# A change to a kernel

A Trainium2 kernel in Tile. Each change is traced through the code before it is run; then its result is given, and at the end why.

## The inputs

From the reference program:

~~~python
D_MODEL = 1024
BATCH = 1
SEQ = 1024
DEPTH = 1
D_RG = D_MODEL
RG_BLOCK_W = 256
RG_BLOCKS = D_RG // RG_BLOCK_W
CONV_W = 4
RG_C = 8.0
HG_EXPAND = 128
HG_HEADS = D_MODEL // HG_EXPAND
HG_DK = HG_EXPAND
HG_DV = D_MODEL // HG_HEADS
HG_CHUNK = 32
F_MIN = 1e-30
D_FF = 4 * D_MODEL
NORM_EPS = 1e-6
SPLIT_SIZES = (D_RG, D_RG, HG_HEADS * HG_DK, HG_HEADS * HG_DK, HG_HEADS * HG_DV, HG_HEADS * HG_DV, D_MODEL, D_MODEL)
D_IN = sum(SPLIT_SIZES)
SPLIT_POINTS = tuple(np.cumsum(SPLIT_SIZES)[:-1].tolist())
kernel_name = 'hybrid_rglru_hgrn2_gated_trunk'
_drawn_inputs = setup_inputs
def setup_inputs(seed: int = 0) -> dict:
    key = jax.random.key(seed)
    ks = jax.random.split(key, 20)
    f32 = jnp.float32
    nrm = lambda k, shape, scale: jax.random.normal(k, shape, f32) * scale
    a_c = jax.random.uniform(ks[10], (DEPTH, D_RG), f32, minval=0.9, maxval=0.999)
    a0 = a_c ** (1.0 / RG_C)
    lam = jnp.log(a0) - jnp.log1p(-a0)
    return {
        'x': jax.random.normal(ks[0], (BATCH, SEQ, D_MODEL), f32),
        'lb_logits': nrm(ks[1], (DEPTH, HG_HEADS * HG_DK), 0.1),
        'norm_mix': 1.0 + nrm(ks[2], (DEPTH, D_MODEL), 0.02),
        'w_in': nrm(ks[3], (DEPTH, D_MODEL, D_IN), D_MODEL ** -0.5),
        'conv_w': nrm(ks[4], (DEPTH, CONV_W, D_RG), CONV_W ** -0.5),
        'conv_b': nrm(ks[5], (DEPTH, D_RG), 0.02),
        'w_r': nrm(ks[6], (DEPTH, RG_BLOCKS, RG_BLOCK_W, RG_BLOCK_W), RG_BLOCK_W ** -0.5),
        'b_r': nrm(ks[7], (DEPTH, D_RG), 0.02),
        'w_i': nrm(ks[8], (DEPTH, RG_BLOCKS, RG_BLOCK_W, RG_BLOCK_W), RG_BLOCK_W ** -0.5),
        'b_i': nrm(ks[9], (DEPTH, D_RG), 0.02),
        'lam': lam,
        'hg_norm': 1.0 + nrm(ks[11], (DEPTH, HG_DV), 0.02),
        'w_out': nrm(ks[12], (DEPTH, D_MODEL, D_MODEL), D_MODEL ** -0.5),
        'norm_mlp': 1.0 + nrm(ks[13], (DEPTH, D_MODEL), 0.02),
        'w_up': nrm(ks[14], (DEPTH, D_MODEL, D_FF), D_MODEL ** -0.5),
        'w_down': nrm(ks[15], (DEPTH, D_FF, D_MODEL), D_FF ** -0.5),
        'norm_final': 1.0 + nrm(ks[16], (D_MODEL,), 0.02),
    }
def setup_inputs(seed=0):
    import zlib
    import numpy as np
    out = dict(_drawn_inputs(seed))
    spreads = {}
    factors = {'norm_mix': 4.769,
     'b_r': 49.143,
     'b_i': 40.889,
     'hg_norm': 21.941,
     'norm_mlp': 13.672,
     'norm_final': 8.175,
     'conv_b': 4.785}
    for name, (base, spread) in spreads.items():
        noise = np.random.default_rng([zlib.crc32(name.encode()), seed]).standard_normal(out[name].shape)
        drawn = base * np.exp(spread * noise) if base else spread * noise
        out[name] = __import__('jax').numpy.asarray(drawn.astype(out[name].dtype))
    for name, factor in factors.items():
        out[name] = (out[name] * factor).astype(out[name].dtype)
    return out
~~~

## The kernel

This version passes the check below. Parts that the changes do not touch are left out, as marked.

~~~python
from contextlib import ExitStack
import numpy as np
import concourse.bass as bass
import concourse.tile as tile
from concourse import mybir
from concourse._compat import with_exitstack
from concourse.masks import make_identity
F32 = mybir.dt.float32
F32R = mybir.dt.float32r
U8 = mybir.dt.uint8
AF = mybir.ActivationFunctionType
ALU = mybir.AluOpType
PSUM = bass.MemoryType.PSUM
DRAM = bass.MemoryType.DRAM
P = 128
D = 1024
S = 1024
T = 512
NC = S // T
NPAIR = 4
EPS = 1e-6
F_MIN = 1e-30
GELU_C = 0.7978845608028654
GROUPS = {"xa": 0, "ga": 1, "q": 2, "f": 3, "v": 4, "g": 5, "ma": 6, "mb": 7}
ORDER = ("xa", "q", "f", "rg", "g", "mb", "ga", "ma")
N_PAIR_TILES = 15
MIX_TILES = NPAIR * N_PAIR_TILES
OUT_TILES = 8
V_TILES = 4
QUADS = 16
LEVELS = (2, 8)
PV_LB, PV_CB, PV_BR, PV_BI, PV_LAM, PV_CW, PV_HG = 0, 8, 16, 24, 32, 40, 72
PV_N = 73
@with_exitstack
def trunk(ctx: ExitStack, tc: tile.TileContext, x, xt1, wts, mlp, pv, gains, mask_f, mask_u, out):
    nc = tc.nc
    V, A, G, PE = nc.vector, nc.scalar, nc.gpsimd, nc.tensor
    const = ctx.enter_context(tc.tile_pool(name="const", bufs=1))
    wp = ctx.enter_context(tc.tile_pool(name="wp", bufs=1))
    ps = ctx.enter_context(tc.tile_pool(name="ps", bufs=1, space=PSUM))
    dram = ctx.enter_context(tc.tile_pool(name="dram", bufs=1, space=DRAM))
    def opened(name, **how):
        cm = tc.tile_pool(name=name, bufs=1, reuse_waits="tile", **how)
        return cm.__enter__(), lambda: cm.__exit__(None, None, None)
    a2y, close_y = opened("a2y")
    a2h, close_h = opened("a2h")
    def bank(tag, name):
        return ps.tile([P, 512], F32, tag=tag, name=name, bufs={"pj": 4, "sc": 2, "hg": 2}[tag])
    seq = []
    for c in range(NC):
        for p in range(NPAIR):
            if p % 2 == 0:
                at = MIX_TILES + OUT_TILES + p // 2 * V_TILES
                seq += list(range(at, at + V_TILES))
            seq += list(range(p * N_PAIR_TILES, (p + 1) * N_PAIR_TILES))
        seq += list(range(MIX_TILES, MIX_TILES + OUT_TILES))
    seq += [MIX_TILES + i for i in (4, 2, 3)]
    ready, made = {}, [0]
    in_order, pe_order = [True], [False]
    def keep(ins):
        if in_order[0]:
            tc.keep_in_program_order(ins)
        return ins
    def split(src, h, lo, engine=V):
        keep(A.copy(h, src))
        keep(engine.tensor_tensor(out=lo, in0=src, in1=h.bitcast(F32), op=ALU.subtract))
    def raw_tile(name):
        return wp.tile([P, 1024], F32, tag="raw", name=name, bufs=4)
    def load_w(i):
        raw = raw_tile(f"raw{i}")
        nc.sync.dma_start(raw, wts[i])
        return raw
    def split_w(i, raw, engine=V):
        h = wp.tile([P, 1024], F32R, tag="w", name=f"wH{i}", bufs=6)
        lo = wp.tile([P, 1024], F32R, tag="w", name=f"wL{i}", bufs=6)
        with tc.high_priority(400):
            split(raw, h, lo, engine)
        return h, lo
    raws = []
    def fill_w(n, engine=V):
        while made[0] < min(n, len(seq)):
            i = seq[made[0]]
            raw = raws.pop(0) if raws else load_w(i)
            ready[made[0]] = split_w(i, raw, engine)
            made[0] += 1
    def get_w(i, ahead=2):
        fill_w(i + ahead + 1)
        return ready.pop(i)
    used = [0]
    def next_w(more=True, ahead=2):
        used[0] += 1
        return get_w(used[0] - 1, ahead) if more else ready.pop(used[0] - 1)
    def mm3(o, ah, al, bh, bl, first, last, goes_on=False):
        how = {"skip_group_check": True} if goes_on else {}
        for a, b, begin, end in ((ah, bl, first, False), (ah, bh, False, False), (al, bh, False, last)):
            ins = PE.matmul(o, a, b, start=begin, stop=end, **how)
            if in_order[0] or pe_order[0]:
                tc.keep_in_program_order(ins)
    ones = const.tile([P, 2, P], F32, tag="ones", name="ones")
    V.memset(ones[:, 0, :], 1.0)
    A.activation(ones[:, 1, 0:1], ones[:, 0, 0:1], AF.Sqrt)
    gcol = ones[:, 1, 8 : 8 + D // P]
    ident = const.tile([P, P], F32, tag="ident", name="ident")
    make_identity(nc, ident)
    pvt = const.tile([P, PV_N], F32, tag="pvt", name="pvt")
    eps_t = const.tile([P, 1], F32, tag="eps", name="eps_t")
    G.memset(eps_t, EPS)
    mhalf = const.tile([P, 8], F32, tag="mhalf", name="mhalf")
    G.memset(mhalf, -0.5)
    def gain_tile(i):
        g = const.tile([P, D], F32, tag="gain", name=f"gain{i}", bufs=1)
        nc.scalar.dma_start(g, gains[i : i + 1, :].to_broadcast([P, D]))
        return g
    def norm_rows(xt, xn, gain, name):
        r = const.tile([P, 1], F32, tag="rstd", name=f"rstd_{name}", bufs=4)
        keep(A.activation(xn, xt, AF.Square, scale=D**-0.5, accum_out=r))
        keep(V.tensor_scalar(r, r, EPS, None, op0=ALU.add))
        keep(G.tensor_tensor(out=r, in0=r, in1=mhalf[:, 0:1], op=ALU.pow))
        keep(V.scalar_tensor_tensor(xn, xt, r[:, 0:1], gain, op0=ALU.mult, op1=ALU.mult))
    def transposed(xn, dst, tt, name):
        for h in range(2):
            pt = bank("hg", f"xT_{name}_{h}")
            for k in range(4):
                keep(PE.transpose(pt[:, k * P : (k + 1) * P], xn[:, (4 * h + k) * P : (4 * h + k + 1) * P], ident))
            cut = slice(tt * P, (tt + 1) * P)
            split(pt.rearrange("p (k t) -> p k t", k=4), dst[0][h][:, :, cut], dst[1][h][:, :, cut])
    def a2_set(pool, name):
        return [
            [pool.tile([P, 4, T], F32R, tag="a2", name=f"{name}{q}{h}", bufs=4) for h in range(2)] for q in ("H", "L")
        ]
    def kt(set_, k):
        return set_[0][k // 4][:, k % 4, :], set_[1][k // 4][:, k % 4, :]
    xt_cm = tc.tile_pool(name="xt", bufs=2)
    xt_pool = xt_cm.__enter__()
    def tile_x(name):
        return xt_pool.tile([P, D], F32, tag="xt", name=name)
    x2d = [dram.tile([P, D], F32, tag=f"x2_{t}", name=f"x2_{t}") for t in range(8)]
    gain0 = []
    mix = tc.tile_pool(name="mix", bufs=1)
    m = mix.__enter__()
    def mt(tag, name, shape=(P, T), dt=F32, bufs=1):
        return m.tile(list(shape), dt, tag=tag, name=name, bufs=bufs)
    mf = mt("mf", "mf", (P, 64))[:, 0:32]
    mu = mt("mu", "mu", (P, 7, 8, 32), U8)
    def small_inputs():
        nc.sync.dma_start(pvt, pv[:, 0:PV_N])
        nc.sync.dma_start(mf, mask_f)
        mu32 = mt("sn", "mu32", (P, 6, P)).rearrange("p a b -> p (a b)")[:, : 7 * 32]
        mu32 = mu32.rearrange("p (i b t) -> p i b t", i=7, b=1)
        nc.sync.dma_start(mu32, mask_u)
        return mu32
    par = const.tile([P, 8, 8], F32, tag="par", name="par")
    lbl = pvt[:, PV_LB : PV_LB + 8]
    lam = pvt[:, PV_LAM : PV_LAM + 8]
    lb, omlb, sp4 = par[:, 0, :], par[:, 1, :], par[:, 2, :]
    t3, t4, t5, t6 = (par[:, i, :] for i in range(3, 7))
    def parameters():
        tc.keep_in_program_order(V.tensor_tensor(out=t3, in0=lbl, in1=lbl, op=ALU.max))
        V.tensor_tensor(out=t3, in0=lbl, in1=t3, op=ALU.subtract)
        A.activation(t4, t3, AF.Sigmoid, scale=-1.0)
        A.activation(t3, t3, AF.Sigmoid)
        V.reciprocal(t4, t4)
        V.tensor_tensor(out=t3, in0=t3, in1=t4, op=ALU.mult)
        V.reciprocal(t4, t3)
        V.tensor_tensor(out=t3, in0=t3, in1=t4, op=ALU.mult)
        V.tensor_tensor(out=lb, in0=t3, in1=t3, op=ALU.subtract)
        V.tensor_scalar(lb, lb, 0.0, 1.0, op0=ALU.max, op1=ALU.min)
        V.tensor_scalar(omlb, lb, -1.0, 1.0, op0=ALU.mult, op1=ALU.add)
        V.tensor_scalar(t3, lam, -1.0, None, op0=ALU.mult)
        V.tensor_tensor(out=t4, in0=t3, in1=lam, op=ALU.min)
        A.activation(t4, t4, AF.Sigmoid)
        V.tensor_scalar(t5, t4, -1.0, 2.0, op0=ALU.mult, op1=ALU.add)
        V.reciprocal(t5, t5)
        V.tensor_tensor(out=t4, in0=t4, in1=t5, op=ALU.mult)
        V.tensor_tensor(out=t5, in0=t4, in1=t4, op=ALU.mult)
        V.tensor_scalar(t6, t5, 1.0 / 17, 1.0 / 15, op0=ALU.mult, op1=ALU.add)
        for n in (13, 11, 9, 7, 5, 3, 1):
            V.tensor_tensor(out=t6, in0=t6, in1=t5, op=ALU.mult)
            V.tensor_scalar(t6, t6, 1.0 / n, None, op0=ALU.add)
        V.tensor_tensor(out=t6, in0=t6, in1=t4, op=ALU.mult)
        V.tensor_scalar(t3, t3, 0.0, None, op0=ALU.max)
        V.scalar_tensor_tensor(t3, t6, 2.0, t3, op0=ALU.mult, op1=ALU.add)
        V.tensor_scalar(sp4, t3, 4.0, None, op0=ALU.mult)
    xcar = const.tile([P, 8, 3], F32, tag="xcar", name="xcar")
    G.memset(xcar, 0.0)
    hcar = const.tile([P, 8], F32, tag="hcar", name="hcar")
# ... lines 187 to 191 left out
    X_TAGS = ("g1", "g2", "on", "xc")
    turned_in, factors = [], []
    def second_rows():
        r = mt("hssq", "rs1", (P, 8), bufs=2)[:, 0:4]
        factors.append(r)
        for j, tag in enumerate(("xcH", "xcL", "f", "kk")):
            turned_in.append(mt(tag, f"xT1{j}", (P, 2, T)))
        for tt in range(4):
            rows = tile_x(f"x{4 + tt}")
            ins = nc.sync.dma_start(rows, x[(4 + tt) * P : (5 + tt) * P, :])
            if tt < 2:
                tc.keep_in_program_order(ins)
            if tt < 3:
                nc.sync.dma_start(turned_in[tt], xt1[tt])
            A.activation(rows, rows, AF.Square, scale=D**-0.5, accum_out=r[:, tt : tt + 1])
        nc.sync.dma_start(turned_in[3], xt1[3])
    def second_factors():
        diag = mt("rr", "rs1diag")
        r = factors[0]
        tc.keep_in_program_order(V.tensor_scalar(r, r, EPS, None, op0=ALU.add))
        G.tensor_tensor(out=r, in0=r, in1=mhalf[:, 0:4], op=ALU.pow)
        for tt in range(4):
            V.tensor_scalar(diag[:, tt * P : (tt + 1) * P], ident, r[:, tt : tt + 1], None, op0=ALU.mult)
        return diag
    def second_norm(diag):
        dst = a2_set(a2h, "hT1")
        everywhere = bank("hg", "rs1")
        for tt in range(4):
            cut = slice(tt * P, (tt + 1) * P)
            PE.matmul(everywhere[:, cut], ones[:, 0, :], diag[:, cut], start=True, stop=True)
        for j in range(4):
            for k in range(2):
                rows, u = turned_in[j][:, k, :], 2 * j + k
                V.scalar_tensor_tensor(rows, rows, gcol[:, u : u + 1], everywhere, op0=ALU.mult, op1=ALU.mult)
            part = slice(2 * (j % 2), 2 * (j % 2) + 2)
            split(turned_in[j], dst[0][j // 2][:, part, :], dst[1][j // 2][:, part, :])
        hT.append(dst)
    def opening():
        dst = a2_set(a2h, "hT0")
        hT.append(dst)
        nc.scalar.dma_start(gcol, pv[:, PV_N : PV_N + D // P])
        diag = mt("seg", "g0diag", (P, 1536))[:, 0:D]
        xts = [mt(X_TAGS[tt], f"x{tt}", (P, D)) for tt in range(4)]
        for what in ("x0", "w0", "x1", "w1", "w2", "x2", "x3"):
            i = int(what[1])
            if what[0] == "x":
                nc.sync.dma_start(xts[i], x[i * P : (i + 1) * P, :])
            else:
                raws.append(load_w(seq[i]))
        warm = bank("pj", "warm")
        def pace(n):
            for _ in range(n):
                keep(PE.matmul(warm[:, 0:P], ones[:, 0, :], ones[:, 0, :], start=True, stop=True))
        pace(7)
        g = const.tile([P, D], F32, tag="gain", name="gain0", bufs=1)
        gain0.append(g)
        pg = [bank("sc", f"gain_ps{h}") for h in range(2)]
        for h in range(2):
            cols = slice(h * 512, (h + 1) * 512)
            block = lambda a, b: (a.unsqueeze(b)).to_broadcast([P, 4, P])
            d4 = diag[:, cols].rearrange("p (c t) -> p c t", c=4)
            keep(V.tensor_tensor(out=d4, in0=block(ident, 1), in1=block(gcol[:, 4 * h : 4 * h + 4], 2), op=ALU.mult))
            keep(PE.matmul(pg[h], ones[:, 0, :], diag[:, cols], start=True, stop=True))
        halves = [slice(0, 512), slice(512, 1024)]
        xns, rs = {}, {}
        def inverse(tt):
            keep(V.reciprocal(rs[tt], rs[tt]))
        def stats(tt, whole=True):
            xns[tt] = mt("f" if tt % 2 == 0 else "tmp", f"xn0{tt}", (P, D))
            r = rs[tt] = const.tile([P, 1], F32, tag="rstd", name=f"rstd_x0{tt}", bufs=4)
            keep(A.activation(xns[tt], xts[tt], AF.Square, scale=D**-0.5, accum_out=r))
            keep(A.activation(r, r, AF.Sqrt, bias=eps_t))
            if whole:
                inverse(tt)
        def scaled(tt):
            for h in range(2):
                xn, xt = xns[tt][:, halves[h]], xts[tt][:, halves[h]]
                keep(V.scalar_tensor_tensor(xn, xt, rs[tt][:, 0:1], pg[h], op0=ALU.mult, op1=ALU.mult))
        pp = [bank("pj", f"pv_00_{tt}") for tt in range(4)]
        w = []
        def product(tt, j, part):
            for k in (2 * j, 2 * j + 1):
                hh, hl = (a[:, tt * P : (tt + 1) * P] for a in kt(dst, k))
                wh, wl = (a[:, k % 2 * 512 : (k % 2 + 1) * 512] for a in w[j])
                for n, (a, b) in enumerate(((hh, wh), (hl, wh)) if part == "h" else ((hh, wl),)):
                    keep(PE.matmul(pp[tt], a, b, start=(k, n, part) == (0, 0, "h"), stop=False))
        stats(0)
        scaled(0)
        fill_w(1, G)
        stats(1, False)
        transposed(xns[0], dst, 0, "x00")
        inverse(1)
        scaled(1)
        fill_w(2, G)
        fill_w(3)
        w.extend(next_w(False) for _ in range(3))
        for tt in range(4):
            for j, part in ((0, "h"), (0, "l"), (1, "h"), (2, "h")):
                product(tt, j, part)
            if tt < 3:
                transposed(xns[tt + 1], dst, tt + 1, f"x0{tt + 1}")
            if tt < 2:
                stats(tt + 2)
                scaled(tt + 2)
            for j in (1, 2):
                product(tt, j, "l")
        in_order[0] = False
        for h in range(2):
            A.copy(g[:, halves[h]], pg[h])
        return pp
    def project(c, name, at=(), do=None):
        pp = [bank("pj", f"pj_{name}_{s}") for s in range(2)]
        for half in range(2):
            wh, wl = next_w()
            for k in range(4):
                hh, hl = kt(hT[c], 4 * half + k)
                for s in range(2):
                    cols = slice(k * 256 + s * P, k * 256 + (s + 1) * P)
                    mm3(pp[s], wh[:, cols], wl[:, cols], hh, hl, half == 0 and k == 0, half == 1 and k == 3)
                    if 8 * half + 2 * k + s in at:
                        do()
        return pp
    def project_v(c, name, begun):
        v = mt("v", f"v_{name}", (P, 4, 512))
        pp = begun or [bank("pj", f"pv_{name}_{tt}") for tt in range(4)]
        def product(tt, j, w):
            cut = slice(tt * P, (tt + 1) * P)
            for k in (2 * j, 2 * j + 1):
                hh, hl = kt(hT[c], k)
                cols = slice(k % 2 * 512, (k % 2 + 1) * 512)
                mm3(pp[tt], hh[:, cut], hl[:, cut], w[0][:, cols], w[1][:, cols], k == 0, k == 7)
        for j in range(3 if begun else 0, V_TILES):
            w = next_w()
            for tt in range(4):
                product(tt, j, w)
        for tt in range(4):
            A.copy(v[:, tt, :], pp[tt])
        return v
    def conv(c, p, pp):
        xc = mt("xc", f"xc{c}{p}", (P, 2, T))
        for s in range(2):
            u = 2 * p + s
            xp = mt("xp", f"xp{c}{u}", (P, T + 64), bufs=2)
            V.tensor_copy(xp[:, 0:3], xcar[:, u, :])
            A.copy(xp[:, 3 : T + 3], pp[s])
            A.activation(
                xc[:, s, :],
                pp[s],
                AF.Identity,
                bias=pvt[:, PV_CB + u : PV_CB + u + 1],
                scale=pvt[:, PV_CW + 24 + u : PV_CW + 25 + u],
            )
            for j in range(3):
# ... lines 345 to 355 left out
        xl = mt("xcL", f"xcL{c}{p}", (P, 2, T), F32R)
        split(xc, xh, xl)
        return xc, xh, xl
    def rg_lru(c, p, xc, xh, xl):
        wh, wl = next_w()
        hs = mt("h", f"h{c}{p}", (P, 2, T))
        for s in range(2):
            u = 2 * p + s
            pr, pi = bank("pj", f"pr{c}{u}"), bank("pj", f"pi{c}{u}")
            for o, k0 in ((pr, 0), (pi, 2)):
                for k in range(2):
                    cols = slice((k0 + k) * 256 + s * P, (k0 + k) * 256 + (s + 1) * P)
                    mm3(o, wh[:, cols], wl[:, cols], xh[:, k, :], xl[:, k, :], k == 0, k == 1)
            w = mt("rw", f"rw{c}{u}")
            A.activation(w, pr, AF.Sigmoid, bias=pvt[:, PV_BR + u : PV_BR + u + 1])
            A.activation(w, w, AF.Tanh, scale=sp4[:, u : u + 1])
            ig = mt("ri", f"ri{c}{u}")
            A.activation(ig, pi, AF.Sigmoid, bias=pvt[:, PV_BI + u : PV_BI + u + 1])
            V.tensor_scalar(w, w, 0.0, None, op0=ALU.max)
            rec = mt("rr", f"rr{c}{u}")
            V.tensor_scalar(rec, w, 1.0, None, op0=ALU.add)
            V.reciprocal(rec, rec)
            A.activation(w, w, AF.Sqrt)
            V.tensor_tensor(out=ig, in0=ig, in1=xc[:, s, :], op=ALU.mult)
            V.scalar_tensor_tensor(w, w, 2.0, rec, op0=ALU.mult, op1=ALU.mult)
# ... lines 381 to 387 left out
    def q_of(c, p, pp):
        q1 = mt("q1", f"q1{c}{p}", (P, 1792))[:, 0:1536].rearrange("p (a b) -> p a b", b=3)
        sg = mt("tmp", f"sq{c}{p}", (P, 2, T))
        r2 = lambda a: a.rearrange("p (a b) -> p a b", b=2)
        for s in range(2):
            b = slice(256 * s, 256 * s + 256)
            A.activation(sg[:, s, :], pp[s], AF.Sigmoid)
            V.tensor_tensor(out=q1[:, b, 0:2], in0=r2(sg[:, s, :]), in1=r2(pp[s]), op=ALU.mult)
        return q1
    def f_of(c, p, pp):
        ff = mt("f", f"f{c}{p}", (P, 2 * T))
        kk = mt("kk", f"kk{c}{p}", (P, 2 * T))
        for s in range(2):
            u = 2 * p + s
            f, k = ff[:, s * T : (s + 1) * T], kk[:, s * T : (s + 1) * T]
            A.activation(f, pp[s], AF.Sigmoid)
            A.activation(k, pp[s], AF.Sigmoid, scale=-1.0)
            V.tensor_scalar(f, f, omlb[:, u : u + 1], lb[:, u : u + 1], op0=ALU.mult, op1=ALU.add)
            V.tensor_scalar(k, k, omlb[:, u : u + 1], None, op0=ALU.mult)
        V.tensor_scalar(ff, ff, F_MIN, 1.0, op0=ALU.max, op1=ALU.min)
        return ff, kk
    def hgrn(c, p, q1, f, kk, v):
        nm = f"{c}{p}"
        mul = lambda o, a, b: V.tensor_tensor(out=o, in0=a, in1=b, op=ALU.mult)
        mul(q1[:, :, 2], q1[:, :, 1], f[:, 1::2])
        dd = mt("dd", f"dd{nm}", (P, 8, 32))
        kb = mt("kb", f"kb{nm}", (P, 2 * T))
        turn = tc.keep_in_program_order
        def small(o, a, b):
            turn(PE.matmul(o, a, b, start=True, stop=True))
        def blocks(keys, rhs, name):
            pt = bank("sc", f"sc{name}_{nm}")[:, : 8 * 48].rearrange("p (n t) -> p n t", n=8)
            for n in range(8):
                for b in range(4):
                    k = 4 * n + b
                    small(pt[32 * b : 32 * b + 32, n, :], keys[:, 32 * k : 32 * k + 32], rhs(k))
            return pt
        def first_level(pt):
            pt = pt.rearrange("p n (a b) -> p n a b", b=3)
            d2 = dd.rearrange("p n (a b) -> p n a b", b=2)
            mf2 = mf.rearrange("p (a b) -> p a b", b=2).unsqueeze(1)
            mul(d2, pt[:, :, :, 0:2], mf2.to_broadcast([P, 8, 16, 2]))
            V.copy_predicated(dd[:, :, 1::2], mu[:, 0, :, 1::2], pt[:, :, :, 2])
        def level(li, cw, pt):
            pt = pt.rearrange("p n (a x) -> p (n a) x", x=6 * cw)
            dg = dd.rearrange("p n (a x) -> p (n a) x", x=4 * cw)
            for d, a in ((1, 0), (2, 3), (3, 5)):
                w = (4 - d) * cw
                m_ = mu[:, 3 * li + d, :, :].rearrange("p n (a x) -> p (n a) x", x=4 * cw)
                V.copy_predicated(dg[:, :, d * cw :], m_[:, :, d * cw :], pt[:, :, a * cw : a * cw + w])
        seg = mt("seg", f"seg{nm}", (P, 1536))
        f4 = f.rearrange("p (a b c) -> p a b c", b=4, c=2)
        qa = mt("qa", f"qa{nm}", (P, 1792)).rearrange("p (a b c) -> p a b c", b=7, c=2)
        mul(
            qa[:, :, 0:4, :],
            q1.rearrange("p (a b) c -> p a b c", b=4)[:, :, :, 0:3:2],
            f4[:, :, :, 0:1].to_broadcast([P, 128, 4, 2]),
        )
        mul(kb[:, 0::2], kk[:, 0::2], f[:, 1::2])
        A.copy(kb[:, 1::2], kk[:, 1::2])
        t4 = seg[:, 0:512]
        mul(t4, f[:, 0::2], f[:, 1::2])
        qb = mt("q1", f"qb{nm}", (P, 1792)).rearrange("p (a b) -> p a b", b=56)
        off = 512
        def take(n):
            nonlocal off
            off += n
            return seg[:, off - n : off]
# ... lines 456 to 521 left out
        before = t16[:, :, 0:1].unsqueeze(3).to_broadcast([P, 8, 2, 32])
        after = t16[:, :, 1:2].to_broadcast([P, 8, 32])
# ... lines 524 to 556 left out
        def step(s, n):
            kv = pkvs[s][:, n * P : (n + 1) * P]
            at = 4 * s + n
            if c == 0 and n == 0:
                V.tensor_copy(state(s, 1), kv)
            else:
                V.scalar_tensor_tensor(
                    state(s, n + 1), state(s, n), t128[:, at : at + 1], kv, op0=ALU.mult, op1=ALU.add
                )
# ... lines 566 to 597 left out
        rs = mt("hrs", f"hrs{nm}", (P, 8), bufs=2)
        G.tensor_tensor(out=rs, in0=ssq, in1=mhalf, op=ALU.pow)
        mul(on, on, rs.unsqueeze(2).to_broadcast([P, 8, P]))
        return on
    def gates(c, p, h, scores, dst):
        on = []
        def go_on():
            with tc.high_priority(300):
                try:
                    next(scores)
                except StopIteration as end:
                    on.append(end.value)
        next(scores)
        pg = project(c, f"g{c}{p}")
# ... lines 612 to 619 left out
        V.tensor_tensor(out=g2, in0=g2, in1=t, op=ALU.mult)
# ... lines 621 to 629 left out
        V.tensor_scalar(t, t, 0.044715, 1.0, op0=ALU.mult, op1=ALU.add)
        V.tensor_tensor(out=t, in0=t, in1=g1, op=ALU.mult)
        A.activation(t, t, AF.Tanh, scale=GELU_C)
        V.scalar_tensor_tensor(g1, t, 1.0, g1, op0=ALU.add, op1=ALU.mult)
# ... lines 634 to 644 left out
        V.scalar_tensor_tensor(g1, g1, 0.5, h, op0=ALU.mult, op1=ALU.mult)
        for s in range(2):
            V.tensor_tensor(out=t[:, s, :], in0=g1[:, s, :], in1=t[:, s, :], op=ALU.mult)
            V.tensor_tensor(out=t[:, s, :], in0=t[:, s, :], in1=g2[:, s, :], op=ALU.add)
            split(t[:, s, :], *kt(dst, 2 * p + s))
    def out_proj(c, ys, res, done, between=lambda: None):
        for hf in range(2):
            pp = [bank("pj", f"po{c}{hf}{tt}") for tt in range(4)]
# ... lines 653 to 668 left out
    def res0(tt, hf):
        return rows0[tt][:, hf * 512 : (hf + 1) * 512]
    def done0(tt, hf, xs):
        nc.sync.dma_start(x2d[tt][:, hf * 512 : (hf + 1) * 512], xs)
    xnd = [dram.tile([P, D], F32, tag=f"xn_{t}", name=f"xn_{t}") for t in range(4)]
    def early_norm(tt):
        xn = tile_x(f"xna_h{tt}")
        norm_rows(rows0[tt], xn, gain1, f"h{tt}")
        nc.sync.dma_start(xnd[tt], xn)
    sumd = [dram.tile([P, 2, 1024], F32, tag=f"sum{q}", name=f"sum{q}") for q in range(2)]
    def early_sums(q):
        ta, tb = tile_x(f"qa{q}"), tile_x(f"qb{q}")
        nc.sync.dma_start(ta, mlp[q, 0])
        nc.sync.dma_start(tb, mlp[q, 1])
        (a11, a21), (a12, a22) = ((t[:, 0:512], t[:, 512:1024]) for t in (ta, tb))
        V.tensor_tensor(out=a22, in0=a21, in1=a22, op=ALU.add)
        V.tensor_tensor(out=a21, in0=a21, in1=a11, op=ALU.add)
        V.tensor_tensor(out=a11, in0=a22, in1=a11, op=ALU.add)
        V.tensor_tensor(out=a12, in0=a11, in1=a12, op=ALU.add)
        for k, half in ((0, a22), (1, a11), (2, a21), (3, a12)):
            nc.sync.dma_start(sumd[q][:, k // 2, k % 2 * 512 : (k % 2 + 1) * 512], half)
# ... lines 690 to 722 left out
    PLAN = (
# ... lines 724 to 726 left out
    BANK = {"X": "pj", "Y": "sc", "Z": "hg"}
    def combos(b11, b21, b22, b12):
        V.tensor_tensor(out=b11, in0=b11, in1=b12, op=ALU.subtract)
        V.tensor_tensor(out=b12, in0=b22, in1=b12, op=ALU.subtract)
        V.scalar_tensor_tensor(b22, b11, -1.0, b22, op0=ALU.mult, op1=ALU.subtract)
        V.scalar_tensor_tensor(b21, b22, -1.0, b21, op0=ALU.mult, op1=ALU.subtract)
    pad, close_pad = opened("pad", side="right")
    pad.tile([P, 56], F32, tag="pad", name="pad")
    h2p = [opened(f"h2{i}", side="right") for i in range(4)]
    HOME = {"T4": 0, "B22": 0, "T3": 0, "B21": 1, "n2": 2, "t1": 2, "B11": 3}
    n2p, close_n2 = opened("n2")
    hop = {
        o: [h2p[HOME[o]][0].tile([P, 4, T], F32R, tag=o + q, name=f"h2{o}{q}") for q in ("H", "L")]
        for _, _, o in PLAN
        if o != "T4"
    }
    def rows_tile(tag, name):
        return n2p.tile([P, D], F32, tag=tag, name=name)
    x2s, xna, xns = {}, {}, {}
    for tt in (2, 0, 1):
        xna[tt] = rows_tile(f"a{tt}", f"xna{tt}")
    for tt in range(2):
        xns[tt] = rows_tile(f"n{tt}", f"xn_h{4 + tt}")
    for tt in range(2):
        x2s[tt] = rows_tile(f"s{tt}", f"x2s{tt}")
    xna[3] = rows_tile("a3", "xna3")
    for what in ("a0", "a1", "s0", "s1", "a2", "a3"):
        tt = int(what[1])
        if what[0] == "a":
            nc.sync.dma_start(xna[tt], xnd[tt])
        else:
            nc.sync.dma_start(x2s[tt], x[(4 + tt) * P : (5 + tt) * P, :])
    def cut(tt):
        return slice(tt * P, (tt + 1) * P)
    def op_split(src, o, tt, engine=V):
        split(src.rearrange("p (k t) -> p k t", k=4), hop[o][0][:, :, cut(tt)], hop[o][1][:, :, cut(tt)], engine)
    def turned(xn, tag, name, pin):
        for h in range(2):
            pt = bank(tag, f"xT_{name}_{h}")
            for k in range(4):
                t = PE.transpose(pt[:, k * P : (k + 1) * P], xn[:, (4 * h + k) * P : (4 * h + k + 1) * P], ident)
                if pin:
                    tc.keep_in_program_order(t)
            A.copy(xn[:, h * 512 : (h + 1) * 512], pt)
    def early_half(tt):
        turned(xna[tt], "hg", f"h{tt}", True)
        op_split(xna[tt][:, 0:512], "B11", tt)
        op_split(xna[tt][:, 512:1024], "B21", tt)
    sums_of = {}
    def stats(tt, hf):
        cols = slice(hf * 512, (hf + 1) * 512)
        first = tt not in sums_of
        if first:
            sums_of[tt] = const.tile([P, 2], F32, tag="ossq", name=f"ssq_h{4 + tt}", bufs=8)
        r = sums_of[tt]
        xn = xns[tt]
        mine = r[:, 0:1] if first else r[:, 1:2]
        A.activation(xn[:, cols], x2s[tt][:, cols], AF.Square, scale=D**-0.5, accum_out=mine)
        if not first:
            V.tensor_scalar(mine, mine, r[:, 0:1], EPS, op0=ALU.add, op1=ALU.add)
            G.tensor_tensor(out=mine, in0=mine, in1=mhalf[:, 0:1], op=ALU.pow)
            V.scalar_tensor_tensor(xn, x2s[tt], mine, gain1, op0=ALU.mult, op1=ALU.mult)
    def parts(tt):
        return [t[tt][:, h * 512 : (h + 1) * 512] for t in (xna, xns) for h in range(2)]
    def late_rows(tt, tag, pin):
        turned(xns[tt], tag, f"h{4 + tt}", pin)
# ... lines 793 to 813 left out
    for part in range(2):
# ... lines 815 to 822 left out
        done = {(tt, hf): 0 for tt in tts for hf in range(2)}
        def unit(hf, j, rows):
            for tt in rows:
                if (tt, hf) not in pp:
# ... lines 827 to 840 left out
        for i, (hf, j) in enumerate(units):
# ... lines 842 to 845 left out
            if part == 0 and i in (4, 5):
                k = i - 4
                w = h2p[HOME["T4"]][0].tile([P, 2, 1024], F32R, tag="T4" + "HL"[k], name=f"wE{k}")
# ... lines 849 to 871 left out
            if part == 1 and i == 5:
                hop["T4"] = [
                    h2p[HOME["T4"]][0].tile([P, 4, T], F32R, tag="T4" + q, name=f"h2T4{q}") for q in ("H", "L")
# ... lines 875 to 878 left out
    def load_quad(i, raws=raw_tile):
        raw_q[i] = [raws(f"q{i}{h}") for h in range(2)]
        for h in range(2):
            nc.sync.dma_start(raw_q[i][h], mlp[i, h])
    def quad_steps(i, pools, raws=raw_tile):
# ... lines 884 to 898 left out
        def single():
            many = 3 if pools[0] is w1p else 2
            t = pools[0].tile([P, 2, 512], F32R, tag="w1", name=f"wA11{i}", bufs=many)
            split(raw_q[i][0][:, 0:512], t[:, 0, :], t[:, 1, :])
            ops["A11"] = (t[:, 0, :], t[:, 1, :])
        def pair(src, names):
            def go():
                h, lo = (pools[1].tile([P, 1024], F32R, tag="w", name=f"w{names[0]}{i}{q}", bufs=6) for q in "HL")
                split(src(), h, lo)
                for j, o in enumerate(names):
                    cols = slice(j * 512, (j + 1) * 512)
                    ops[o] = (h[:, cols], lo[:, cols])
            return go
        def one(o, t):
            cols = slice(512, 1024) if o == "A22" else slice(0, 512)
            split(raw_q[i][0 if o == "A11" else 1][:, cols], t[:, 0, :], t[:, 1, :])
            ops[o] = (t[:, 0, :], t[:, 1, :])
# ... lines 916 to 923 left out
    work, b_of, bank_of, e_of = {}, {}, {}, {}
    def products(q, step, inside=lambda k: None):
        bk, wo, ho = PLAN[step]
        first = (q, bk) not in bank_of
        if first:
            bank_of[q, bk] = bank(BANK[bk], f"u{bk}{q}")
        o = bank_of[q, bk]
        wh, wl = ops_w[q][wo]
        hh, hl = hop[ho]
        for k in range(4):
            cols = slice(k * P, (k + 1) * P)
            mm3(o, wh[:, cols], wl[:, cols], hh[:, k, :], hl[:, k, :], first and k == 0, k == 3, not first)
            inside(k)
    w_first = [a2y.tile([P, 4, 512], F32R, tag="a2", name=f"wA1{j}", bufs=4) for j in range(2)]
# ... lines 938 to 949 left out
    def last_rows(k):
        if k in (1, 3):
            tt = 2 + k // 2
            nc.sync.dma_start(x2d[4 + tt], x2s[tt])
            late_rows(tt, "sc", True)
# ... lines 955 to 958 left out
    e_first = a2y.tile([P, 4, T], F32, tag="a2", name="e0_01", bufs=4)
    for o in ("t1", "n2", "T3", "B22", "T4"):
        for tt in (2, 3):
# ... lines 962 to 971 left out
    U_GROUPS = (("B11", "B21"), ("B22",), ("t1", "T4"), ("n2", "T3"))
    u_d = {
        (q, g): dram.tile([P, 2 * len(g) * T], F32, tag=f"u{q}{g[0]}", name=f"u{q}{g[0]}")
# ... lines 975 to 978 left out
    def u_tile(pool, q, g, many):
        t = pool.tile([P, 2, len(g), T], F32R, tag=f"u{len(g)}", name=f"u{q}{g[0]}", bufs=many[len(g) - 1])
        u_ops[q].update({o: (t[:, 0, j, :], t[:, 1, j, :]) for j, o in enumerate(g)})
        return t
    def hidden(q, step):
        products(q, step)
        emptied(q, step)
    def emptied(q, step):
        if q not in b_of:
            b_of[q] = up.tile([P, 4, T], F32, tag="b", name=f"b{q}", bufs=2)
        o, b = bank_of[q, PLAN[step][0]], b_of[q]
        if step < 3:
            early = q < 2 and step == 0
            e_of[q, step] = e_first[:, q, :] if early else up.tile([P, T], F32, tag="e", name=f"e{step}_{q}", bufs=4)
# ... lines 993 to 1004 left out
        def made(g, src):
            t = u_tile(pool, q, g, many)
            split(src, t[:, 0], t[:, 1])
            if not keep_it:
                nc.sync.dma_start(u_d[q, g], t.rearrange("p a b c -> p (a b c)").bitcast(F32))
# ... lines 1010 to 1018 left out
    work[1]["one"]("A22", w1p.tile([P, 2, 512], F32R, tag="w1", name="wA22_1", bufs=3))
    for q in range(QUADS):
# ... lines 1021 to 1023 left out
        for step in range(7):
# ... lines 1025 to 1035 left out
            for k in {2: ("sums", "a", "b"), 5: ("c",), 6: ("d",)}.get(step, ()):
                if n > QUADS and k == "d":
                    pair = [wp.tile([P, 1024], F32R, tag="w", name=f"wA22{n}{j}", bufs=6) for j in range(2)]
# ... lines 1039 to 1041 left out
            if n > QUADS and step == 3:
                work[n]["one"]("A12", w1p.tile([P, 2, 512], F32R, tag="w1", name=f"wA12{n}", bufs=3))
        if q < QUADS - 1:
            hidden_ops(q, ust, (1, 3), q == QUADS - 2)
    for _, close in reversed(h2p):
# ... lines 1047 to 1075 left out
    x2 = [(acc0, acc1)[t // 4].tile([P, D], F32, tag="acc", name=f"acc{t}", bufs=4) for t in range(8)]
    def raw_late(name):
        return late_raw.tile([P, 1024], F32, tag="raw", name=name, bufs=4)
    def load_u(q, pool, many):
        u_ops[q] = {}
        for g in U_GROUPS:
            t = u_tile(pool, q, g, many)
            nc.sync.dma_start(t.rearrange("p a b c -> p (a b c)").bitcast(F32), u_d[q, g])
    n_kb = QUADS // 2
    order = [QUADS - 2, QUADS - 1] + list(range(QUADS - 2))
# ... lines 1086 to 1092 left out
    for t in (0, 4, 1, 5, 2, 6, 3, 7):
        nc.scalar.dma_start(x2[t], x2d[t])
    gain2 = gain_tile(2)
    ADDS = (
# ... lines 1097 to 1100 left out
    def finish(t, hf, whole):
        cols = slice(hf * 512, (hf + 1) * 512)
        if t not in ssqs:
            ssqs[t] = const.tile([P, 2], F32, tag="ossq", name=f"ossq{t}", bufs=8)
        mine, other = ssqs[t][:, hf : hf + 1], ssqs[t][:, 1 - hf : 2 - hf]
        junk = raw_tile(f"junk{t}{hf}")
        A.activation(junk[:, 0:512], x2[t][:, cols], AF.Square, accum_out=mine)
        if not whole:
            A.activation(mine, mine, AF.Identity, bias=eps_t, scale=1.0 / D)
            G.tensor_tensor(out=x2[t][:, cols], in0=x2[t][:, cols], in1=gain2[:, cols], op=ALU.mult)
        else:
            A.activation(mine, mine, AF.Sqrt, bias=other, scale=1.0 / D)
            V.reciprocal(mine, mine)
            V.scalar_tensor_tensor(x2[t][:, cols], x2[t][:, cols], mine, gain2[:, cols], op0=ALU.mult, op1=ALU.mult)
            tc.keep_in_program_order(nc.sync.dma_start(out[t * P : (t + 1) * P, cols], x2[t][:, cols]))
            cols = slice((1 - hf) * 512, (2 - hf) * 512)
            A.activation(x2[t][:, cols], x2[t][:, cols], AF.Copy, scale=mine)
            tc.keep_in_program_order(nc.sync.dma_start(out[t * P : (t + 1) * P, cols], x2[t][:, cols]))
    for kb in range(n_kb):
        last = kb + 1 == n_kb
        qs = order[2 * kb : 2 * kb + 2]
        for half in range(2):
# ... lines 1123 to 1130 left out
            for step, (bk, wo, uo), prs in [
                (i, plan, prs) for prs in ([(pr,) for pr in pairs] if alone else [pairs]) for i, plan in enumerate(PLAN)
            ]:
                for pr in prs:
                    first = (bk, pr) not in banks
                    if first:
                        banks[bk, pr] = bank(BANK[bk], f"d{bk}{kb}{pr}")
                    cut = slice(pr * P, (pr + 1) * P)
                    for i, q in enumerate(qs):
                        wh, wl = ops_w[QUADS + q][wo]
                        uh, ul = u_ops[q][uo]
                        in_order[0] = alone
                        mm3(banks[bk, pr], uh[:, cut], ul[:, cut], wh, wl, first and i == 0, i == 1, not first)
                        in_order[0] = False
                for pr in prs:
                    _, ci, cj, op = ADDS[step]
                    dst = x2[pr + 4 * cj][:, ci * 512 : (ci + 1) * 512]
                    V.tensor_tensor(out=dst, in0=dst, in1=banks[bk, pr], op=op)
                    if last and step >= 3:
                        finish(pr + 4 * cj, ci, step >= 5)
# ... lines 1151 to 1158 left out
def _pairs(w):
    n = w.shape[1] // 256
    t = w.reshape(2, 4, P, n, 256).transpose(3, 0, 2, 1, 4)
    return t.reshape(n, 2, P, 1024)
def _weights(w_in, w_r, w_i, w_out):
    tiles = []
    win = _pairs(w_in)
    for p in range(NPAIR):
        for name in ORDER:
            if name == "rg":
                r = np.concatenate([w_r[p].reshape(2, P, 256), w_i[p].reshape(2, P, 256)])
                tiles.append(r.transpose(1, 0, 2).reshape(1, P, 1024))
            else:
                tiles.append(win[GROUPS[name] * 4 + p])
    wo = w_out.reshape(4, 2, P, 2, 512).transpose(3, 0, 2, 1, 4)
    tiles.append(wo.reshape(8, P, 1024))
    at = GROUPS["v"] * 1024
    wv = w_in[:, at : at + 1024].reshape(4, 2, P, 2, 512).transpose(3, 0, 2, 1, 4)
    tiles.append(wv.reshape(8, P, 1024))
    return np.ascontiguousarray(np.concatenate(tiles))
def _mlp_quads(w_up, w_down):
    order = [(0, 0), (1, 0), (0, 1), (1, 1)]
    up = w_up.reshape(2, 4, P, QUADS, 2, P).transpose(3, 4, 0, 2, 1, 5)
    up = np.stack([up[:, i, j].reshape(QUADS, P, 512) for i, j in order], axis=1)
    down = w_down.reshape(QUADS, 2, P, 2, 512).transpose(0, 3, 1, 2, 4)
    down = np.stack([down[:, i, j] for i, j in order], axis=1)
    both = np.concatenate([up, down]).reshape(2 * QUADS, 2, 2, P, 512).transpose(0, 1, 3, 2, 4)
    return np.ascontiguousarray(both.reshape(2 * QUADS, 2, P, 1024))
def _masks():
    s = (np.arange(P) % 32)[:, None]
    t = np.arange(32)[None, :]
    mu = np.zeros((P, 7, 1, 32), np.float32)
    mu[:, 0, 0, :] = (t % 2 == 1) & (s == t - 1)
    for i, c in enumerate(LEVELS):
        for d in (1, 2, 3):
            mu[:, 3 * i + d, 0, :] = (s // (4 * c) == t // (4 * c)) & (s // c == t // c - d)
    return (s == t).astype(np.float32), mu
def kernel(
    x, lb_logits, norm_mix, w_in, conv_w, conv_b, w_r, b_r, w_i, b_i, lam, hg_norm, w_out, norm_mlp, w_up, w_down,
    norm_final,
):
    import concourse.bacc as _bacc
    from concourse.bass_utils import run_bass_kernel_spmd as _run
    asf = lambda a: np.asarray(a)
    wts = _weights(asf(w_in)[0], asf(w_r)[0], asf(w_i)[0], asf(w_out)[0])
    rows = [asf(lb_logits)[0], asf(conv_b)[0], asf(b_r)[0], asf(b_i)[0], asf(lam)[0]] + [asf(conv_w)[0, j] for j in range(4)]
    pv = [r.reshape(8, P) for r in rows] + [asf(hg_norm)[0].reshape(1, P), asf(norm_mix)[0].reshape(8, P)]
    pv = np.concatenate(pv)
    mf, mu = _masks()
    arrays = {
        "x_in": np.ascontiguousarray(asf(x)[0]),
        "xt_in": np.ascontiguousarray(asf(x)[0, T:].T.reshape(4, 2, P, T).transpose(0, 2, 1, 3)),
        "wts_in": wts,
        "mlp_in": _mlp_quads(asf(w_up)[0], asf(w_down)[0]),
        "pv_in": np.ascontiguousarray(pv.T),
        "gains_in": np.ascontiguousarray(np.stack([asf(norm_mix)[0], asf(norm_mlp)[0], asf(norm_final)])),
        "maskf_in": mf,
        "masku_in": mu,
    }
    nc = _bacc.Bacc("TRN2", target_bir_lowering=False, num_devices=1, dynamic_dma_scratch_size=1024)
    args = [nc.dram_tensor(n, a.shape, mybir.dt.from_np(a.dtype), kind="ExternalInput").ap() for n, a in arrays.items()]
    o = nc.dram_tensor("y_out", (S, D), F32, kind="ExternalOutput").ap()
    with tile.TileContext(nc) as tc:
        trunk(tc, *args, o)
    r = _run(nc, [arrays], core_ids=[0])
    return r.results[0]["y_out"].reshape(1, S, D)
~~~

## The check

Each version is built for the chip and then run in the instruction-level simulator with its race detector on. The run must end, and the outputs must be finite and agree with the reference within bounds. A version can fail by a data race, a semaphore race, a deadlock, NaN or inf, wrong values, a read of memory that it has not written, or a refusal by the build. The simulator fills memory that was never written with NaN and refuses most reads of bytes that still belong to an earlier tile. Tile gives a tile its slot at its first write; tiles of one tag take their slots in the order in which the code first writes them, while other ready work may be reordered; a deadlock over slots is found when the kernel is built.

## Change 1, to the kernel above

~~~diff
--- before.py
+++ after.py
@@ -32,7 +32,7 @@
 PV_LB, PV_CB, PV_BR, PV_BI, PV_LAM, PV_CW, PV_HG = 0, 8, 16, 24, 32, 40, 72
 PV_N = 73
 @with_exitstack
-def trunk(ctx: ExitStack, tc: tile.TileContext, x, xt1, wts, mlp, pv, gains, mask_f, mask_u, out):
+def trunk(ctx: ExitStack, tc: tile.TileContext, x, xt0, xt1, wts, mlp, pv, gains, mask_f, mask_u, out):
     nc = tc.nc
     V, A, G, PE = nc.vector, nc.scalar, nc.gpsimd, nc.tensor
     const = ctx.enter_context(tc.tile_pool(name="const", bufs=1))
@@ -117,13 +117,6 @@
         keep(V.tensor_scalar(r, r, EPS, None, op0=ALU.add))
         keep(G.tensor_tensor(out=r, in0=r, in1=mhalf[:, 0:1], op=ALU.pow))
         keep(V.scalar_tensor_tensor(xn, xt, r[:, 0:1], gain, op0=ALU.mult, op1=ALU.mult))
-    def transposed(xn, dst, tt, name):
-        for h in range(2):
-            pt = bank("hg", f"xT_{name}_{h}")
-            for k in range(4):
-                keep(PE.transpose(pt[:, k * P : (k + 1) * P], xn[:, (4 * h + k) * P : (4 * h + k + 1) * P], ident))
-            cut = slice(tt * P, (tt + 1) * P)
-            split(pt.rearrange("p (k t) -> p k t", k=4), dst[0][h][:, :, cut], dst[1][h][:, :, cut])
     def a2_set(pool, name):
         return [
             [pool.tile([P, 4, T], F32R, tag="a2", name=f"{name}{q}{h}", bufs=4) for h in range(2)] for q in ("H", "L")
@@ -135,7 +128,6 @@
     def tile_x(name):
         return xt_pool.tile([P, D], F32, tag="xt", name=name)
     x2d = [dram.tile([P, D], F32, tag=f"x2_{t}", name=f"x2_{t}") for t in range(8)]
-    gain0 = []
     mix = tc.tile_pool(name="mix", bufs=1)
     m = mix.__enter__()
     def mt(tag, name, shape=(P, T), dt=F32, bufs=1):
@@ -230,74 +222,101 @@
         dst = a2_set(a2h, "hT0")
         hT.append(dst)
         nc.scalar.dma_start(gcol, pv[:, PV_N : PV_N + D // P])
-        diag = mt("seg", "g0diag", (P, 1536))[:, 0:D]
-        xts = [mt(X_TAGS[tt], f"x{tt}", (P, D)) for tt in range(4)]
-        for what in ("x0", "w0", "x1", "w1", "w2", "x2", "x3"):
+        cols = [mt(X_TAGS[tt], f"xT0{tt}", (P, 8, P)) for tt in range(4)]
+        rows = [mt(tag, f"x{tt}", (P, D)) for tt, tag in enumerate(("f", "tmp", "kk", "h"))]
+        for what in ("x0", "t0", "w0", "x1", "w1", "t1", "w2", "x2", "t2", "x3", "t3"):
             i = int(what[1])
             if what[0] == "x":
-                nc.sync.dma_start(xts[i], x[i * P : (i + 1) * P, :])
+                nc.sync.dma_start(rows[i], x[i * P : (i + 1) * P, :])
+            elif what[0] == "t":
+                nc.sync.dma_start(cols[i], xt0[i].rearrange("p (k t) -> p k t", k=8))
             else:
                 raws.append(load_w(seq[i]))
         warm = bank("pj", "warm")
+        everywhere = bank("sc", "rs0")
+        diag = mt("seg", "rs0diag", (P, 1536))[:, 0:T]
+        rs = {}
         def pace(n):
             for _ in range(n):
                 keep(PE.matmul(warm[:, 0:P], ones[:, 0, :], ones[:, 0, :], start=True, stop=True))
-        pace(7)
-        g = const.tile([P, D], F32, tag="gain", name="gain0", bufs=1)
-        gain0.append(g)
-        pg = [bank("sc", f"gain_ps{h}") for h in range(2)]
-        for h in range(2):
-            cols = slice(h * 512, (h + 1) * 512)
-            block = lambda a, b: (a.unsqueeze(b)).to_broadcast([P, 4, P])
-            d4 = diag[:, cols].rearrange("p (c t) -> p c t", c=4)
-            keep(V.tensor_tensor(out=d4, in0=block(ident, 1), in1=block(gcol[:, 4 * h : 4 * h + 4], 2), op=ALU.mult))
-            keep(PE.matmul(pg[h], ones[:, 0, :], diag[:, cols], start=True, stop=True))
-        halves = [slice(0, 512), slice(512, 1024)]
-        xns, rs = {}, {}
+        def cut(tt):
+            return slice(tt * P, (tt + 1) * P)
+        def squares(tt):
+            r = rs[tt] = const.tile([P, 1], F32, tag="rstd", name=f"rstd_x0{tt}", bufs=4)
+            keep(A.activation(rows[tt], rows[tt], AF.Square, scale=D**-0.5, accum_out=r))
+        def root(tt):
+            keep(A.activation(rs[tt], rs[tt], AF.Sqrt, bias=eps_t))
         def inverse(tt):
             keep(V.reciprocal(rs[tt], rs[tt]))
-        def stats(tt, whole=True):
-            xns[tt] = mt("f" if tt % 2 == 0 else "tmp", f"xn0{tt}", (P, D))
-            r = rs[tt] = const.tile([P, 1], F32, tag="rstd", name=f"rstd_x0{tt}", bufs=4)
-            keep(A.activation(xns[tt], xts[tt], AF.Square, scale=D**-0.5, accum_out=r))
-            keep(A.activation(r, r, AF.Sqrt, bias=eps_t))
-            if whole:
-                inverse(tt)
-        def scaled(tt):
+            keep(V.tensor_scalar(diag[:, cut(tt)], ident, rs[tt][:, 0:1], None, op0=ALU.mult))
+        def carried(tt):
+            keep(PE.matmul(everywhere[:, cut(tt)], ones[:, 0, :], diag[:, cut(tt)], start=True, stop=True))
+        def weighted(h):
+            c4 = cols[0][:, 4 * h : 4 * h + 4, :]
+            g4 = gcol[:, 4 * h : 4 * h + 4].unsqueeze(2).to_broadcast([P, 4, P])
+            keep(V.tensor_tensor(out=c4, in0=c4, in1=g4, op=ALU.mult))
+        def scaled(tt, h):
+            c4 = cols[tt][:, 4 * h : 4 * h + 4, :]
+            if tt == 0:
+                e4 = everywhere[:, cut(tt)].unsqueeze(1).to_broadcast([P, 4, P])
+                keep(V.tensor_tensor(out=c4, in0=c4, in1=e4, op=ALU.mult))
+                return
+            for k in range(4):
+                u = 4 * h + k
+                keep(
+                    V.scalar_tensor_tensor(
+                        c4[:, k, :], c4[:, k, :], gcol[:, u : u + 1], everywhere[:, cut(tt)], op0=ALU.mult, op1=ALU.mult
+                    )
+                )
+        def parted(tt):
             for h in range(2):
-                xn, xt = xns[tt][:, halves[h]], xts[tt][:, halves[h]]
-                keep(V.scalar_tensor_tensor(xn, xt, rs[tt][:, 0:1], pg[h], op0=ALU.mult, op1=ALU.mult))
+                split(cols[tt][:, 4 * h : 4 * h + 4, :], dst[0][h][:, :, cut(tt)], dst[1][h][:, :, cut(tt)])
         pp = [bank("pj", f"pv_00_{tt}") for tt in range(4)]
         w = []
         def product(tt, j, part):
             for k in (2 * j, 2 * j + 1):
-                hh, hl = (a[:, tt * P : (tt + 1) * P] for a in kt(dst, k))
+                hh, hl = (a[:, cut(tt)] for a in kt(dst, k))
                 wh, wl = (a[:, k % 2 * 512 : (k % 2 + 1) * 512] for a in w[j])
                 for n, (a, b) in enumerate(((hh, wh), (hl, wh)) if part == "h" else ((hh, wl),)):
                     keep(PE.matmul(pp[tt], a, b, start=(k, n, part) == (0, 0, "h"), stop=False))
-        stats(0)
-        scaled(0)
+        squares(0)
+        root(0)
+        weighted(0)
+        inverse(0)
+        pace(12)
+        carried(0)
+        pace(3)
+        weighted(1)
         fill_w(1, G)
-        stats(1, False)
-        transposed(xns[0], dst, 0, "x00")
+        squares(1)
+        scaled(0, 0)
+        scaled(0, 1)
+        parted(0)
+        root(1)
         inverse(1)
-        scaled(1)
         fill_w(2, G)
+        scaled(1, 0)
+        scaled(1, 1)
         fill_w(3)
         w.extend(next_w(False) for _ in range(3))
         for tt in range(4):
-            for j, part in ((0, "h"), (0, "l"), (1, "h"), (2, "h")):
+            product(tt, 0, "h")
+            if tt == 0:
+                carried(1)
+            for j, part in ((0, "l"), (1, "h"), (2, "h")):
                 product(tt, j, part)
             if tt < 3:
-                transposed(xns[tt + 1], dst, tt + 1, f"x0{tt + 1}")
+                parted(tt + 1)
             if tt < 2:
-                stats(tt + 2)
-                scaled(tt + 2)
+                squares(tt + 2)
+                root(tt + 2)
+                inverse(tt + 2)
+                carried(tt + 2)
+                for h in range(2):
+                    scaled(tt + 2, h)
             for j in (1, 2):
                 product(tt, j, "l")
         in_order[0] = False
-        for h in range(2):
-            A.copy(g[:, halves[h]], pg[h])
         return pp
     def project(c, name, at=(), do=None):
         pp = [bank("pj", f"pj_{name}_{s}") for s in range(2)]
@@ -1207,6 +1226,7 @@
     mf, mu = _masks()
     arrays = {
         "x_in": np.ascontiguousarray(asf(x)[0]),
+        "xt0_in": np.ascontiguousarray(asf(x)[0, :T].reshape(4, P, 8, P).transpose(0, 3, 2, 1).reshape(4, P, D)),
         "xt_in": np.ascontiguousarray(asf(x)[0, T:].T.reshape(4, 2, P, T).transpose(0, 2, 1, 3)),
         "wts_in": wts,
         "mlp_in": _mlp_quads(asf(w_up)[0], asf(w_down)[0]),
~~~

### Trace

1. Diff, in order.
- The `trunk` signature gains `xt0` between `x` and `xt1`.
- `transposed` goes, and with it its `hg` banks and PE transposes. The `gain0` list goes.
- `opening` loads: `cols` in tags g1, g2, on, xc, shape (P,8,P); `rows` in tags f, tmp, kk, h, shape (P,D). Four new DMAs read `xt0[i]`.
- `everywhere` is one `sc` bank, replacing two. `diag` is `seg` [:, 0:512].
- New or rewritten helpers: `cut`, `squares`, `root`, `inverse`, `carried`, `weighted`, `scaled`, `parted`. `product` uses `cut(tt)`.
- The call sequence is rewritten: `pace(12)`, `pace(3)`, and `carried(1)` inside the `tt == 0` trip.
- The `A.copy` into `gain0` goes.
- The host adds `xt0_in`.

2. Arguments. The dict order is x_in, xt0_in, xt_in, wts_in, and so on. `trunk(tc, *args, o)` binds them to x, xt0, xt1, wts. They match.

3. Host layout. `reshape(4, P, 8, P)` has axes (tt, row, k, col), and `transpose(0, 3, 2, 1)` gives (tt, col, k, row). So `cols[i][p,k,t]` = x[128i+t, 128k+p]. For i=0, k=0 that is features 0..127 on partitions. For i=3, k=7 it is features 896..1023 and rows 384..511. `gcol[p,u]` is norm_mix[128u+p], from `pv.T` columns 73..80. `kt(dst,k)` wants feature block k, tokens on the free axis. All three agree.

4. Sizes. Each `cols` tile is 8*128*4 = 4096 B per partition, the same as the old (P,D) tiles in those tags. `rows` are also 4096 B. Visible users of f and kk are (P, 2*T) or (P,2,T) and of tmp and h (P,2,T), each 4096 B. `seg` keeps shape (P,1536). No tag grows. The const `gain` tag still has `gain_tile`.

5. Slots. Tag `pj` has four banks: `warm`, then `pv_00_0..3`. `pv_00_3` needs a freed bank. The last `pace` matmul is emitted before any `product`, so `warm` can be released by then. Tag `sc` has two banks and one is taken. Tags f and kk are also used by `second_rows`; its call site is left out, so its position relative to `opening` is not shown. In the visible code each `rows` tile has its last use inside `opening`, so the slot can come free.

6. Do removed names have other readers? No printed line outside `opening` reads `gain0` or calls `transposed`. Left-out lines cannot be judged.

7. Statistics. `squares` writes the Square in place into `rows[tt]`, with the sum of x²/1024 in r. `root` gives sqrt(r + eps) through `bias=eps_t`, and `inverse` the reciprocal. `diag[:, cut(tt)]` = ident * r. `carried(tt)` multiplies ones by that diagonal: every partition of `everywhere[:, cut(tt)]` holds r for token t. The maths is right, and fp32 operands go to PSUM. `rstd` has bufs=4 and four tiles are used.

8. Operands. `scaled(0,h)` multiplies an SBUF tensor by a broadcast PSUM view. For other tt, `scalar_tensor_tensor` takes one SBUF tensor, an SBUF [P,1] scalar and one PSUM tensor. The PSUM page of the Trainium skill permits at most one tensor input from PSUM; each instruction has one. The output is SBUF.

9. Bank bits. Each `carried` has `start=True` into the same bank. The PSUM page says the first matmul's flag clears has_written bits, not data, so columns 0:128 survive the later writes. Each is a single-matmul group, so nothing accumulates. That closes.

10. Who writes each column range of `everywhere` before it is read? Tile 0: `squares(0)`, `root(0)`, `weighted(0)`, `inverse(0)`, `pace(12)`, `carried(0)` writes columns 0:128. Then come `pace(3)`, `weighted(1)` and `fill_w(1, G)`. `scaled(0, 0)` and `scaled(0, 1)` read columns 0:128, after that write. Its gain is applied for both halves: `weighted(0)` covers k 0..3 and `weighted(1)` k 4..7. Tile 0 is right, and `parted(0)` follows.

11. Tile 1: `squares(1)` comes earlier, then `root(1)` and `inverse(1)`, which writes `diag[:, 128:256]`. Next in the text are `fill_w(2, G)`, `scaled(1, 0)`, `scaled(1, 1)`. Each reads `everywhere[:, cut(1)]`, columns 128:256, four times. Has `carried(1)` run? Its only call is
`if tt == 0: carried(1)`
inside the loop, after `product(0, 0, "h")`. That loop follows `fill_w(3)` and `w.extend(...)`, both of which follow the `scaled(1, ...)` calls. No helper between calls `carried`: `fill_w` only splits weights.

12. Can scheduling rescue this? Dependencies are recorded from the order in which instructions are traced. The read of columns 128:256 is traced first and the matmul write second, so the edge is write-after-read: the matmul waits for the VectorE reads. The reads have no producer for those columns. The tile has its slot from `carried(0)`, which wrote only 0:128.

13. Could an earlier tile have left values there? `everywhere` is the first `sc` tile in `opening`, and the old code's first `sc` tiles were at the same place. `warm` is a `pj` bank and writes only its own columns 0:128. Nothing printed writes `sc` columns 128:256 earlier. If an earlier owner existed, the bytes would still be another tile's data.

14. Tiles 2 and 3: in trips tt=0 and tt=1, `squares`, `root`, `inverse`, `carried(tt + 2)`, then `scaled(tt + 2, h)`. Write precedes read for columns 256:384 and 384:512. `parted(2)` comes in trip 1 and `parted(3)` in trip 2, both before their products. These are sound; tile 1 alone has the inverted pair.

15. Deadlock: `carried(1)` waits for `scaled(1, 1)` on VectorE, which waits for `cols[1]`, `gcol` and earlier queue items. None of those needs a PE instruction behind `carried(1)`. PE's `product(0, 0, "h")` needs `parted(0)`, emitted earlier. There is no cycle.

16. Weighing. Layout, gain, banks and operand rules hold. The one fault is certain on every schedule: `scaled(1, 0)` is expected to read `everywhere[:, 128:256]` before any instruction has written it. The fill there is NaN, which would go on into `cols[1]`, hT0 and the v products, but the unwritten read is met first. The forecast is a read of never-written memory, with NaN as its consequence.

Verdict before the run: it reads memory that it has not written, or goes out of bounds (chance of passing: 3 in 100).

### Result

The version read memory that it had not written, or went out of bounds.

~~~text
RuntimeError: Attempt to read data for psum tensor rs0_143 (id: 2) accessed memory that's uninitialized
~~~

## Why change 1 failed

Another version passed the same check. Against the failing version:

~~~diff
--- before.py
+++ after.py
@@ -109,7 +109,7 @@
     G.memset(mhalf, -0.5)
     def gain_tile(i):
         g = const.tile([P, D], F32, tag="gain", name=f"gain{i}", bufs=1)
-        nc.scalar.dma_start(g, gains[i : i + 1, :].to_broadcast([P, D]))
+        tc.keep_in_program_order(nc.scalar.dma_start(g, gains[i : i + 1, :].to_broadcast([P, D])))
         return g
     def norm_rows(xt, xn, gain, name):
         r = const.tile([P, 1], F32, tag="rstd", name=f"rstd_{name}", bufs=4)
@@ -128,6 +128,7 @@
     def tile_x(name):
         return xt_pool.tile([P, D], F32, tag="xt", name=name)
     x2d = [dram.tile([P, D], F32, tag=f"x2_{t}", name=f"x2_{t}") for t in range(8)]
+    gain0 = []
     mix = tc.tile_pool(name="mix", bufs=1)
     m = mix.__enter__()
     def mt(tag, name, shape=(P, T), dt=F32, bufs=1):
@@ -295,14 +296,15 @@
         root(1)
         inverse(1)
         fill_w(2, G)
-        scaled(1, 0)
-        scaled(1, 1)
-        fill_w(3)
-        w.extend(next_w(False) for _ in range(3))
+        w.extend(next_w(False) for _ in range(2))
         for tt in range(4):
             product(tt, 0, "h")
             if tt == 0:
                 carried(1)
+                for h in range(2):
+                    scaled(1, h)
+                fill_w(3)
+                w.append(next_w(False))
             for j, part in ((0, "l"), (1, "h"), (2, "h")):
                 product(tt, j, part)
             if tt < 3:
~~~

The message names the PSUM tensor `rs0`, which is `everywhere`. It does not name the reading instruction, but in the code only the `scaled(1, ...)` calls read a range of `everywhere` that no earlier line has written, and `scaled(1, 0)` comes first. After `inverse(1)` and `fill_w(2, G)` the change calls `scaled(1, 0)` and `scaled(1, 1)`. For tile 1 each reads `everywhere[:, cut(1)]`, columns 128 to 255, in four `scalar_tensor_tensor` instructions. At that point only `carried(0)` has written the bank, and only columns 0 to 127. The sole writer of the other range, `carried(1)`, stands later in the text, inside the `tt == 0` trip after `product(0, 0, "h")`. Tile takes dependencies from traced order, so the read gets no producer and the matmul merely waits behind it.

The repair removes the two early calls and puts `for h in range(2): scaled(1, h)` directly after `carried(1)`. It moves `fill_w(3)` and the third `next_w(False)` there as well, behind the scaling. The passing version also keeps the DMA of `gain_tile` in program order and restores the empty list `gain0`; neither touches `everywhere`. The multiply then depends on the matmul, so this is a cure and does not merely silence the check.

The deciding rule, a PSUM range must be written before it is read, comes from the message and the code. A chip would be harmed too: the PSUM page says nothing resets PSUM data within a process, so tile 1 would be scaled by zeros or leftovers instead of its norm factors (not run).

The trace in hindsight. The forecast was right and by the real cause. Steps 11 and 12 decided it: the only call of `carried(1)` is traced after both `scaled(1, ...)` calls, so columns 128 to 255 have no producer. Step 13 ruled out an earlier writer among the printed lines, and the message settles that doubt by calling the memory uninitialized. Steps 5 and 6 named left-out lines, the call site of `second_rows` and possible readers of `gain0`, without resting the verdict on them; the error came from the simulator, so the build had finished without a deadlock over slots and without stopping at a removed name. The NaN consequence in step 16 was not run, since the check stopped at the read.

To carry over. When a computation is restaged so that one PSUM tile is filled slice by slice from separate helper calls, list for every slice the writing call and the first reading call in program order, including calls tucked into one trip of a loop.
